# A change to a kernel

A Trainium2 kernel in Tile. Each change is traced through the code before it is run; then its result is given, and at the end why.

## The inputs

From the reference program:

~~~python
D_MODEL = 1024
BATCH = 1
SEQ = 512
DEPTH = 2
DEC_BATCH = 8
DEC_SEQ = 1
PAST_LEN = 4096
PAGE_SIZE = 128
N_AB = (DEPTH + 1) // 2
N_C = DEPTH // 2
D_S5 = D_MODEL // 2
S5_GROUP = 16
S5_GROUPS = D_S5 // S5_GROUP
S5_STATE = 64
D_HG = D_MODEL // 2
HG_DK = 128
HG_HEADS = D_HG // HG_DK
HG_DV = D_HG // HG_HEADS
HG_CHUNK = 16
D_AB_IN = D_S5 + 4 * D_HG
D_CONF = D_MODEL
CONF_W = 31
N_MEM = 256
X_HEADS = 4
X_HEAD_DIM = D_MODEL // X_HEADS
D_FF = ((8 * D_MODEL // 3 + 127) // 128) * 128
FFN_W = 3
EPS = 1e-6
N_NORMS = 7
NG_MIX_PRE, NG_MIX_POST, NG_X_PRE, NG_X_POST, NG_FFN_PRE, NG_FFN_POST, NG_MEM = range(N_NORMS)
kernel_name = 'hybrid_s5_hgrn2_conformer_decoder_step'
~~~

The reference program's inputs, by name, type and shape:

~~~text
x_prompt: float32 [1, 512, 1024]
x_sample: float32 [8, 1, 1024]
cache_mem_k: float32 [2, 8, 256, 4, 256]
cache_mem_v: float32 [2, 8, 256, 4, 256]
state_s5_re: float32 [1, 8, 32, 64]
state_s5_im: float32 [1, 8, 32, 64]
state_hgrn: float32 [1, 8, 4, 128, 128]
state_conf: float32 [1, 8, 30, 1024]
state_ffn: float32 [2, 8, 2, 2816]
mem_prompt: float32 [1, 256, 1024]
norm_gains: float32 [2, 7, 1024]
w_ab_in: float32 [1, 1024, 2560]
w_ab_out: float32 [1, 1024, 1024]
s5_lambda_re: float32 [1, 32, 64]
s5_lambda_im: float32 [1, 32, 64]
s5_b_re: float32 [1, 32, 64, 16]
s5_b_im: float32 [1, 32, 64, 16]
s5_c_re: float32 [1, 32, 16, 64]
s5_c_im: float32 [1, 32, 16, 64]
s5_d: float32 [1, 512]
s5_log_dt: float32 [1, 32]
s5_w_glu: float32 [1, 512, 512]
s5_b_glu: float32 [1, 512]
hg_lb_logits: float32 [1, 512]
hg_gnorm: float32 [1, 512]
w_conf_in: float32 [1, 1024, 2048]
conf_dw: float32 [1, 31, 1024]
conf_dw_b: float32 [1, 1024]
conf_ln_g: float32 [1, 1024]
conf_ln_b: float32 [1, 1024]
w_conf_out: float32 [1, 1024, 1024]
w_xq: float32 [2, 1024, 1024]
w_xk: float32 [2, 1024, 1024]
w_xv: float32 [2, 1024, 1024]
w_xo: float32 [2, 1024, 1024]
w_ffn_in: float32 [2, 1024, 5632]
ffn_dw: float32 [2, 3, 2816]
ffn_dw_b: float32 [2, 2816]
w_ffn_out: float32 [2, 2816, 1024]
~~~

## The kernel

This version passes the check below. Parts that the changes do not touch are left out, as marked.

~~~python
import math
from contextlib import ExitStack
import numpy as np
import concourse.bass as bass
import concourse.tile as tile
from concourse import mybir
F32 = mybir.dt.float32
F32R = mybir.dt.float32r
I32 = mybir.dt.int32
AF = mybir.ActivationFunctionType
ALU = mybir.AluOpType
AX = mybir.AxisListType
PSUM = bass.MemoryType.PSUM
DRAM = bass.MemoryType.DRAM
P = 128
D = 1024
KC = D // P
LP = 512
NB = 8
NT = LP + NB
HALVES = ((256, 0, 256), (512, 256, 264))
DEPTH = 2
NM = 256
XH = 4
NFF = 22
THIRDS = ((0, 8), (8, 15), (15, 22))
QUARTERS = ((0, 6), (6, 12), (12, 17), (17, 22))
CW = 31
EPS = 1e-6
NG = 32
# ... lines 31 to 34 left out
HH = 4
G_MIX_PRE, G_MIX_POST, G_X_PRE, G_X_POST, G_FFN_PRE, G_FFN_POST, G_MEM = range(7)
_col = [0]
def _cols(n):
    a = _col[0]
    _col[0] += n
    return a
PC_G = _cols(DEPTH * 7 * KC)
PC_D = _cols(4)
PC_BG = _cols(4)
PC_LB = _cols(4)
PC_GN = _cols(4)
PC_CW = _cols(CW * KC)
PC_CB = _cols(KC)
PC_LG = _cols(KC)
PC_LNB = _cols(KC)
PC_FW = _cols(DEPTH * 3 * NFF)
PC_FB = _cols(DEPTH * NFF)
NPAR = _col[0]
_col[0] = 0
S_LR, S_LI, S_DT = _cols(16), _cols(16), _cols(16)
S_BR, S_BI, S_CR, S_CI = _cols(256), _cols(256), _cols(256), _cols(256)
S_H0 = _cols(256)
NS5P = _col[0]
NCONST = 256 + 128 + 8 + 1
NSLAB = 37
def trunk(ctx, tc, I, O, dbg=None):
    nc = tc.nc
    V, A, G, T = nc.vector, nc.scalar, nc.gpsimd, nc.tensor
    const = ctx.enter_context(tc.tile_pool(name="const", bufs=1))
    xres = ctx.enter_context(tc.tile_pool(name="xres", bufs=1))
    slabs = ctx.enter_context(tc.tile_pool(name="slabs", bufs=NSLAB))
    wpool = ctx.enter_context(tc.tile_pool(name="wpool", bufs=3))
    small = ctx.enter_context(tc.tile_pool(name="small", bufs=4))
    psA = ctx.enter_context(tc.tile_pool(name="psA", bufs=3, space=PSUM))
    psB = ctx.enter_context(tc.tile_pool(name="psB", bufs=2, space=PSUM))
    def slab(name, dt=F32, n=NT):
        return slabs.tile([P, n], dt, tag="slab", name=name)
    def pa(name):
        return psA.tile([P, 1024], F32, tag="pa", name=name)
    def pb(name):
        return psB.tile([P, 512], F32, tag="pb", name=name)
    def act(out, in_, f, **kw):
        A.activation(out, in_, f, **kw)
    def tt(e, out, a, b, op):
        e.tensor_tensor(out, a, b, op=op)
    def stt(out, in0, s, in1, op0, op1):
        V.scalar_tensor_tensor(out, in0, s, in1, op0=op0, op1=op1)
    def ts(e, out, in0, s1, s2, op0, op1=None):
        if op1 is None:
            e.tensor_scalar(out, in0, s1, None, op0=op0)
        else:
            e.tensor_scalar(out, in0, s1, s2, op0=op0, op1=op1)
    MUL, ADD, SUB = ALU.mult, ALU.add, ALU.subtract
    def f32(t):
        return t.bitcast(F32)
    par = const.tile([P, NPAR], F32, name="par")
    cst = const.tile([P, NCONST], F32, name="cst")
    nc.sync.dma_start(par, I["par"])
    nc.sync.dma_start(cst, I["cst"])
    ident = cst[:, 0:128]
# ... lines 96 to 99 left out
    x = [xres.tile([P, NT], F32, name=f"x{c}") for c in range(KC)]
    def gain(l, kind, c):
        a = PC_G + (l * 7 + kind) * KC + c
        return par[:, a:a + 1]
    def pcol(base, c):
        return par[:, base + c:base + c + 1]
    def load_w(src, lo_eng=None, nk=KC, n=P):
        raw = wpool.tile([P, nk, n], F32, tag="wraw", name="wraw", bufs=4)
        nc.sync.dma_start(raw, src)
        hi = wpool.tile([P, nk, n], F32R, tag="whi", name="whi")
        lo = wpool.tile([P, nk, n], F32R, tag="wlo", name="wlo")
        act(hi, raw, AF.Copy)
        tt(lo_eng or V, lo, raw, f32(hi), SUB)
        return hi, lo
    def mm(ps, w, acts, last=True, first=True):
        wh, wl = w
        n = len(acts)
        for k, (hi, lo) in enumerate(acts):
            for i, (a, b) in enumerate(((wh, hi), (wh, lo), (wl, hi))):
                for o, c0, m in HALVES:
                    T.matmul(ps[:, o:o + m], a[:, k, :], b[:, c0:c0 + m],
                             start=first and k == 0 and i == 0,
                             stop=last and k == n - 1 and i == 2)
        return ps[:, 256:256 + NT]
    def mm_multi(pss, ws, acts):
        for k in range(len(acts)):
            for ps, w in zip(pss, ws):
                mm(ps, (w[0][:, k:k + 1], w[1][:, k:k + 1]), acts[k:k + 1], first=k == 0, last=k == len(acts) - 1)
        return [ps[:, 256:256 + NT] for ps in pss]
    def column_sums(accs):
        out = []
        for _, c0, n in HALVES:
            b = pb("pcs")
            for i, a in enumerate(accs):
                T.matmul(b[:, :n], ones, a[:, c0:c0 + n], start=i == 0, stop=i == len(accs) - 1)
            out.append((b[:, :n], slice(c0, c0 + n)))
        return out
    def rstd(accs, n):
        y, s_ = slab("rstd"), slab("rs")
        for ps, cs_ in column_sums(accs):
            act(y[:, cs_], ps, AF.Abs_reciprocal_sqrt, scale=1.0 / n, bias=eps)
            act(s_[:, cs_], y[:, cs_], AF.Square, scale=math.sqrt(0.5 / n))
            stt(s_[:, cs_], ps, n * EPS, s_[:, cs_], ADD, MUL)
            V.scalar_tensor_tensor(y[:, cs_], s_[:, cs_], 1.5, y[:, cs_], op0=SUB, op1=MUL, reverse0=True)
        return y
    class Sum:
        def __init__(self, n, engines=None):
            self.n, self.i, self.acc, self.engines = n, 0, {}, engines
        def add(self, sq):
            i = self.i
            self.i += 1
            if self.engines is None:
                e = "last" if i == self.n - 1 else G
            else:
                e = self.engines[i % len(self.engines)]
            if e in self.acc:
                tt(e, self.acc[e], self.acc[e], sq, ADD)
            else:
                self.acc[e] = sq
        def parts(self):
            return list(self.acc.values())
    def split(src, g, name, lo_eng=None):
        hi = slab(name + "h", F32R)
        lo = slab(name + "l", F32R)
        if g is None:
            act(hi, src, AF.Copy)
            tt(lo_eng or V, lo, src, f32(hi), SUB)
        else:
            act(hi, src, AF.Copy, scale=g)
            stt(lo, src, g, f32(hi), MUL, SUB)
        return hi, lo
    def norm_parts(l, kind):
        s = Sum(KC, (V, G))
        xs = []
        def piece(c):
            xs.append(split(x[c], gain(l, kind, c), "xn"))
        def rest():
            for c in range(KC):
                sq = slab("sq")
                act(sq, x[c], AF.Square)
                s.add(sq)
            return rstd(s.parts(), D)
        return xs, piece, rest
    def project_first(xs, n, load):
        ws = [load(i) for i in range(n)]
        return mm_multi([pa("pf") for _ in range(n)], ws, xs)
    def out_proj(w_of, acts, l, kind, lo_eng=None, first=()):
        s = Sum(KC)
        ys = []
        for n in range(KC):
            ps = first[n] if n < len(first) else mm(pa("po"), load_w(w_of(n), lo_eng), acts)
            sq = slab("sqy")
            act(sq, ps, AF.Square)
            y = slab("y")
            act(y, ps, AF.Copy, scale=gain(l, kind, n))
            s.add(sq)
            ys.append((y, None))
        return ys, s.parts()
    def boundary(ys, accs, l2=None, kind2=None):
        rp = rstd(accs, D)
        if l2 is not None:
            xs, piece, rest = norm_parts(l2, kind2)
        for c in range(KC):
            t = slab("t")
            y, g = ys[c]
            if g is None:
                tt(V, t, y, rp, MUL)
            else:
                stt(t, y, g, rp, MUL, MUL)
            tt(V if c < 2 else G, x[c], x[c], t, ADD)
            if l2 is not None:
                piece(c)
            else:
                nc.sync.dma_start(O["yT"][:, c, :], x[c])
        if l2 is not None:
            return xs, rest
    def mixer0():
        for c in range(KC):
            nc.sync.dma_start(x[c], I["xT"][:, c, :])
        xs, piece, rest = norm_parts(0, G_MIX_PRE)
        for c in range(KC):
            piece(c)
        def perm(ap):
            return ap.rearrange("p (s k) -> p k s", s=TS5)
        def nat(ap):
            return ap.rearrange("p (k s) -> p k s", s=TS5)
        ya = [None] * 4
        yb = [None] * 4
        with ExitStack() as es:
            s5 = es.enter_context(tc.tile_pool(name="s5", bufs=1))
            dram = es.enter_context(tc.tile_pool(name="s5d", bufs=1, space=DRAM))
            us = []
            def in_u(ps):
                u = slab("u")
                tt(V, perm(u[:, :LP])[:, 0:32, :], nat(ps[:, 0:256]), nat(r[:, 0:256]), MUL)
                tt(V, perm(u[:, :LP])[:, 32:64, :], nat(ps[:, 256:512]), nat(r[:, 256:512]), MUL)
                tt(V, u[:, LP:], ps[:, 512:520], r[:, LP:], MUL)
                us.append(u)
            sp = s5.tile([P, NS5P], F32, name="sp")
            nc.sync.dma_start(sp, I["s5p"])
            PW = s5.tile([P, 2, 9, 16], F32, name="PW")
            PA = s5.tile([P, 2, 9, 16], F32, name="PA")
            PR = s5.tile([P, 2, 16, 8], F32, name="PR")
            PO = s5.tile([P, 2, 16, 8], F32, name="PO")
            BB = s5.tile([P, 2, 16, 16], F32, name="BB")
            pt_ = [s5.tile([P, 16], F32, name=f"pt{i}") for i in range(8)]
            cm1 = s5.tile([P, 4, 16], F32, name="cm1")
            cm2 = s5.tile([P, 4, 16], F32, name="cm2")
            def cmul(e, o_r, o_i, a_r, a_i, b_r, b_i, t1, t2):
                tt(e, t1, a_r, b_r, MUL)
                tt(e, t2, a_i, b_i, MUL)
                tt(e, o_r, t1, t2, SUB)
                tt(e, t1, a_r, b_i, MUL)
                tt(e, t2, a_i, b_r, MUL)
                tt(e, o_i, t1, t2, ADD)
            def powers(W):
                for n in (1, 2, 4):
                    bc = [W[:, i, n, :][:, None, :].to_broadcast([P, n, 16]) for i in range(2)]
                    cmul(V, W[:, 0, n + 1:2 * n + 1, :], W[:, 1, n + 1:2 * n + 1, :],
                         W[:, 0, 1:n + 1, :], W[:, 1, 1:n + 1, :], bc[0], bc[1],
                         cm1[:, :n, :], cm2[:, :n, :])
            def s5_powers():
                lr, li, ldt = sp[:, S_LR:S_LR + 16], sp[:, S_LI:S_LI + 16], sp[:, S_DT:S_DT + 16]
                dt, mag, th, n, q, z, den, w = pt_
                act(dt, ldt, AF.Exp)
                tt(V, mag, lr, dt, MUL)
                act(mag, mag, AF.Exp)
                tt(V, th, li, dt, MUL)
                big = 12582912.0
                ts(V, n, th, 1.0 / (2 * math.pi), big, MUL, ADD)
# ... lines 270 to 272 left out
                c3 = float(np.float32(2 * math.pi - c1 - c2))
                stt(th, n, -c1, th, MUL, ADD)
                stt(th, n, -c2, th, MUL, ADD)
                stt(th, n, -c3, th, MUL, ADD)
                pi_f = float(np.nextafter(np.float32(math.pi), np.float32(0)))
                ts(V, th, th, pi_f, -pi_f, ALU.min, ALU.max)
# ... lines 279 to 305 left out
                def v(o):
                    return sp[:, o:o + 256].rearrange("p (j c) -> p j c", c=16)
                b1 = s5.tile([P, 16, 16], F32, tag="sop", name="b1", bufs=6)
                b2 = s5.tile([P, 16, 16], F32, tag="sop", name="b2", bufs=6)
# ... lines 310 to 319 left out
            def s5_ops(hf):
                j0 = hf * 8
                js = slice(j0, j0 + 8)
                X = [s5.tile([P, 8, 8, 16], F32, tag="sop", name=f"X{i}", bufs=6) for i in range(2)]
                E = [s5.tile([P, 8, 8, 16], F32, tag="sop", name=f"E{i}", bufs=6) for i in range(2)]
# ... lines 325 to 328 left out
                def cv(o):
                    return sp[:, o:o + 256].rearrange("p (j c) -> p j c", c=16)[:, js, None, :].to_broadcast(full)
                cr, nci = cv(S_CR), cv(S_CI)
                t = s5.tile([P, 8, 8, 16], F32, tag="sop", name="tX", bufs=6)
# ... lines 333 to 338 left out
                t = s5.tile([P, 8, 8, 16], F32, tag="sop", name="tE", bufs=6)
# ... lines 340 to 345 left out
                M = [s5.tile([P, 8, P], F32, tag="sop", name=f"M{i}", bufs=6) for i in range(2)]
# ... lines 347 to 361 left out
                KT = s5.tile([P, 256], F32, tag="KT", name="KT", bufs=1)
# ... lines 363 to 365 left out
                TP = s5.tile([P, 16, 8, 16], F32, tag="TP", name="TP", bufs=1)
# ... lines 367 to 375 left out
            ud = dram.tile([512, NT], F32, name="ud")
            yd = dram.tile([512, NT], F32, name="yd")
            Us = {}
            def s5_u(hf):
                U = s5.tile([P, 16, U5], F32, tag="U", name="U", bufs=1)
# ... lines 381 to 383 left out
                for q in range(2):
# ... lines 385 to 388 left out
                    for s_ in range(TS5):
                        nc.sync.dma_start(U[16 * s_:16 * s_ + 16, gs, NB:NB + NK5],
                                          blk[:, :, s_ * NK5:(s_ + 1) * NK5])
                    nc.sync.dma_start(U[112:128, gs, 0:NB], blk[:, :, LP:NT])
                    nc.sync.dma_start(U[0:16, gs, NB + NK5:U5], blk[:, :, LP:NT])
            def s5_scan(hf):
                M, E, TP = ops[hf]
                U = Us[hf]
                j0 = hf * 8
                js = slice(j0, j0 + 8)
                W = s5.tile([P, 2, 8, 64], F32, tag="WY", name="W", bufs=1)
                Ws = s5.tile([P, 2, 8, NB], F32, tag="Ws", name="Ws", bufs=1)
# ... lines 401 to 418 left out
                nai = s5.tile([P, 8], F32, tag="nai", name="nai", bufs=2)
                ts(V, nai, a8i, -1.0, None, MUL)
                t1 = s5.tile([P, 2, 8, 8], F32, tag="t1", name="t1", bufs=2)
                t2 = s5.tile([P, 2, 8, 8], F32, tag="t2", name="t2", bufs=2)
# ... lines 423 to 429 left out
                B = s5.tile([P, 2, 9, 8], F32, tag="Bs", name="Bs", bufs=2)
# ... lines 431 to 433 left out
                nbi = s5.tile([P, 8], F32, tag="nbi", name="nbi", bufs=2)
# ... lines 435 to 443 left out
                Hs = s5.tile([P, 2, 8, H5], F32, tag="Hs", name="Hs", bufs=1)
# ... lines 445 to 448 left out
                for i, e in ((0, V), (1, G)):
                    m = [s5.tile([P, 7, 8, 8], F32, tag=f"sm{i}{k}", name=f"m{i}{k}") for k in range(2)]
                    tt(e, m[0], Pv[0], Bv[i], MUL)
                    tt(e, m[1], Pv[1], Bv[1 - i], MUL)
                    tt(e, m[0], m[0], m[1], ADD if i else SUB)
                    e.tensor_copy(Hv[:, i, 0], B[:, i, 0:8, :].rearrange("p b j -> p j b"))
                    for q in range(1, 8):
# ... lines 456 to 459 left out
                sh = s5.tile([P, 2, 8, NB], F32, tag="shs", name="shs", bufs=2)
# ... lines 461 to 463 left out
                Y = s5.tile([P, 16, H5], F32, tag="WY", name="Y", bufs=1)
# ... lines 465 to 472 left out
                        T.matmul(o, TP[:, g].rearrange("p t c -> p (t c)"), U[:, g, NB:U5], start=True, stop=False)
                        for i in range(2):
                            T.matmul(o, E[i][g2 * 64:g2 * 64 + 64, j].rearrange("p t c -> p (t c)"),
                                     Hs[g2 * 64:g2 * 64 + 64, i, j, :], start=False, stop=i == 1)
                    for b in range(2):
                        act(Y[:, gq * 8 + b:gq * 8 + 8:2, :], pv[:, b], AF.Copy)
                blk = yd[hf * 256:hf * 256 + 256, :].rearrange("(g c) n -> c g n", c=16)
                for t in range(TS5):
                    nc.sync.dma_start(blk[:, :, t * NK5:(t + 1) * NK5], Y[16 * t:16 * t + 16, :, 0:NK5])
                nc.sync.dma_start(blk[:, :, LP:NT], Y[0:16, :, NK5:H5])
            zs = []
            def s5_out(c):
                y = slab("y5")
                nc.sync.dma_start(y, yd[c * P:(c + 1) * P, :])
                stt(y, us[c], pcol(PC_D, c), y, MUL, ADD)
                act(y, y, AF.Gelu_apprx_tanh)
                zs.append(y)
            def s5_glu(n):
                ps = mm(pa("pg"), load_w(I["w_glu"][n], nk=4), zsp)
                g = slab("g5")
                act(g, ps, AF.Sigmoid, bias=pcol(PC_BG, n))
                tt(V, g, g, zs[n], MUL)
                hi = slab("yah", F32R)
                lo = slab("yal", F32R)
                act(nat(hi[:, :LP]), perm(g[:, :LP]), AF.Copy)
                act(hi[:, LP:], g[:, LP:], AF.Copy)
                tt(V, nat(lo[:, :LP]), perm(g[:, :LP]), nat(f32(hi[:, :LP])), SUB)
                tt(V, lo[:, LP:], g[:, LP:], f32(hi[:, LP:]), SUB)
                ya[n] = (hi, lo)
            lbt = const.tile([P, 4, 4], F32, name="lbt")
            def lower_bound():
                lg = par[:, PC_LB:PC_LB + 4]
                m_, e_, lb, om = (lbt[:, i] for i in range(4))
                ts(V, m_, lg, 1.0, None, MUL)
                tt(V, e_, lg, m_, SUB)
                act(e_, e_, AF.Exp)
                V.reciprocal(m_, e_)
                tt(V, e_, e_, m_, MUL)
                tt(V, lb, e_, e_, SUB)
                ts(V, om, lb, -1.0, 1.0, MUL, ADD)
            hz = {}
            def proj(h):
                def one(n, name):
                    ps = mm(pa("ph"), load_w(I["w_ab_in"][n]), xs)
                    z = slab(name)
                    tt(V, z, ps, r, MUL)
                    return z
                q = one(4 + h, "hq")
                t = slab("hs")
                act(t, q, AF.Sigmoid)
                tt(G, q, q, t, MUL)
                f = one(8 + h, "hf")
                act(f, f, AF.Sigmoid)
                ts(G, f, f, lbt[:, 3, h:h + 1], lbt[:, 2, h:h + 1], MUL, ADD)
                v = one(12 + h, "hv")
                og = one(16 + h, "hg")
                act(og, og, AF.Sigmoid)
                hz[h] = (q, f, v, og)
            pu = project_first(xs, 3, lambda n: load_w(I["w_ab_in"][n]))
            r = rest()
            for n in range(3):
                in_u(pu[n])
            s5_powers()
            lower_bound()
            ps = mm(pa("pu"), load_w(I["w_ab_in"][3]), xs)
            in_u(ps)
            s5_u(0)
            s5_ops(0)
            proj(0)
            s5_scan(0)
            s5_u(1)
            s5_ops(1)
            proj(1)
            s5_scan(1)
            proj(2)
            for c in range(4):
                s5_out(c)
            proj(3)
        with ExitStack() as es:
            hg = es.enter_context(tc.tile_pool(name="hg", bufs=1))
            mk = hg.tile([P, 4, P], I32, name="mk")
            nc.sync.dma_start(mk, I["hmask"])
            HS = range(HH)
            def hslab(name, n=LP):
                return hg.tile([P, n], F32, tag="hsl", name=name, bufs=22)
            S0, kvs = {}, {}
            k, vt, Q, att, F, S, o = {}, {}, {}, {}, {}, {}, {}
            for h in HS:
                q, f, v, og = hz[h]
                k[h] = slab("hk")
                ts(G, k[h], f, -1.0, 1.0, MUL, ADD)
                S0[h] = hg.tile([P, NB, P], F32, tag="S0", name="S0", bufs=2)
                nc.sync.dma_start(S0[h], I["hgS"][:, h])
                pt = pb("pvt")
                for c in range(4):
                    T.transpose(pt[:, c * P:(c + 1) * P], v[:, c * P:(c + 1) * P], ident)
                vt[h] = hslab("vt")
                act(vt[h], pt, AF.Copy)
                Q[h] = hslab("hQ")
                tt(V, Q[h], q[:, :LP], f[:, :LP], MUL)
                att[h] = hslab("hatt")
                F[h] = f[:, :LP]
            def ch(c):
                return slice(c * P, (c + 1) * P)
            def scores(h, ps, qq):
                for c in range(4):
                    T.matmul(ps[:, ch(c)], k[h][:, ch(c)], qq[:, ch(c)], start=True, stop=True)
            def v4(t):
                return t.rearrange("p (c n) -> p c n", c=4)
            for h in HS:
                ps = pb("pat")
                scores(h, ps, hz[h][0])
                tt(V, v4(att[h]), v4(ps), ident[:, None, :].to_broadcast([P, 4, P]), MUL)
            ftile = [hg.tile([P, 512], F32, tag="F", name="F", bufs=4) for h in HS]
            fo = 0
            far = {}
            for lev in range(7):
                hh = 1 << lev
                nb = LP // (2 * hh)
                for h in HS:
# ... lines 593 to 595 left out
                    elif lev == 3:
# ... lines 597 to 599 left out
                        scores(h, ps, Q[h])
                    else:
                        ps = far[h]
                        for c in range(4):
# ... lines 604 to 618 left out
                    F[h] = Fn
                fo += nb
            for h in HS:
                pt = pb("pkt")
                for c in range(4):
                    T.transpose(pt[:, ch(c)], k[h][:, ch(c)], ident)
                kt = hslab("kt")
                act(kt, pt, AF.Copy)
                pkv = pb("pkv")
                for c in range(4):
                    T.matmul(pkv[:, ch(c)], kt[:, ch(c)], vt[h][:, ch(c)], start=True, stop=True)
                S[h] = hslab("hS")
                act(S[h][:, 0:P], pkv[:, 0:P], AF.Copy)
                for c in range(1, 4):
                    stt(S[h][:, ch(c)], S[h][:, ch(c - 1)], F[h][:, c:c + 1], pkv[:, ch(c)], MUL, ADD)
                nc.sync.dma_start(O["p_hgrn"][:, h, :], S[h][:, 3 * P:])
            for h in HS:
                po = pb("pho")
                for c in range(4):
                    T.matmul(po[:, ch(c)], vt[h][:, ch(c)], att[h][:, ch(c)], start=True, stop=c == 0)
                    if c:
                        T.matmul(po[:, ch(c)], S[h][:, ch(c - 1)], Q[h][:, ch(c)], start=False, stop=True)
                o[h] = slab("ho")
                act(o[h][:, :LP], po, AF.Copy)
            for h in HS:
                q, f, v, og = hz[h]
                ptk = pb("pst")
                T.transpose(ptk[0:NB, 0:P], k[h][:, LP:NT], ident)
                T.transpose(ptk[0:NB, P:2 * P], v[:, LP:NT], ident)
                kvs = hg.tile([NB, 2 * P], F32, tag="kvs", name="kvs", bufs=2)
                act(kvs, ptk[0:NB, 0:2 * P], AF.Copy)
                vd = hg.tile([NB, NB, P], F32, tag="vd", name="vd", bufs=1)
                tt(G, vd, kvs[:, None, P:2 * P].to_broadcast([NB, NB, P]),
                   bmask[0:NB, :, None].to_broadcast([NB, NB, P]), MUL)
                tt(G, S0[h], S0[h], f[:, LP:NT, None].to_broadcast([P, NB, P]), MUL)
                pkv2 = pa("pkv2")
                for b in range(2):
                    T.matmul(pkv2[:, b * 512:(b + 1) * 512], kvs[:, 0:P],
                             vd[:, b * 4:b * 4 + 4, :].rearrange("p b n -> p (b n)"), start=True, stop=True)
                S0f = S0[h].rearrange("p b n -> p (b n)")
                tt(V, S0f, S0f, pkv2, ADD)
                nc.sync.dma_start(O["s_hgrn"][:, h], S0[h])
                pos = pb("phs")
                for b in range(NB):
                    T.matmul(pos[:, b:b + 1], S0[h][:, b, :], q[:, LP + b:LP + b + 1], start=True, stop=True)
                act(o[h][:, LP:], pos[:, :NB], AF.Copy)
            for h in HS:
                sq = slab("hsq")
                act(sq, o[h], AF.Square)
                rp = rstd([sq], P)
                stt(o[h], o[h], pcol(PC_GN, h), rp, MUL, MUL)
                tt(G, o[h], o[h], hz[h][3], MUL)
                yb[h] = split(o[h], None, "yb")
            zsp = [split(z, None, "z") for z in zs]
            for n in range(4):
                s5_glu(n)
            mem_norm()
            res = out_proj(lambda n: I["w_ab_out"][n], ya + yb, 0, G_MIX_POST)
        return res
    POOL_CONV = (1, 4, 6)
    def mixer1(xs, rest):
        l = 1
        with ExitStack() as es:
            cf = es.enter_context(tc.tile_pool(name="cf", bufs=1))
            hist = cf.tile([P, KC, CW - 1, NB], F32, name="chist")
            nc.sync.dma_start(hist, I["stc"])
            nc.sync.dma_start(O["s_conf"][:, :, 0:CW - 2, :], hist[:, :, 1:, :])
            cw = par[:, PC_CW:PC_CW + CW * KC].rearrange("p (c j) -> p c j", j=CW)
            hs = cf.tile([P, KC, NB], F32, name="chs")
            def ext(name, n=NT):
                return cf.tile([P, n], F32, tag="cx", name=name, bufs=11)
            us, cs = [], []
            ssum = Sum(KC, (V, G))
            csum = Sum(KC, (V, G))
            def gate(n, pg, pu):
                g = slab("cg")
                tt(V, g, pg, r, MUL)
                act(g, g, AF.Sigmoid)
                u = slab("cu")
                tt(V, u, pu, r, MUL)
                tt(V, u, u, g, MUL)
                nc.sync.dma_start(O["p_conf"][:, n, :], u[:, LP - (CW - 1):LP])
                nc.sync.dma_start(O["s_conf"][:, n, CW - 2, :], u[:, LP:])
                us.append(u)
            def conv(n):
                u = us[n]
                c = ext("cc")
                act(c, u, AF.Identity, scale=cw[:, n, CW - 1:CW], bias=pcol(PC_CB, n))
                tt(V, c[:, LP:], c[:, LP:], hs[:, n, :], ADD)
                for d in range(1, CW):
                    w = cw[:, n, CW - 1 - d:CW - d]
                    if n in POOL_CONV:
                        t = ext("ct", LP)
                        act(t[:, d:], u[:, 0:LP - d], AF.Copy, scale=w)
                        tt(G, c[:, d:LP], c[:, d:LP], t[:, d:], ADD)
                    else:
                        stt(c[:, d:LP], u[:, 0:LP - d], w, c[:, d:LP], MUL, ADD)
                cs.append(c)
            wl = lambda n: load_w(I["w_conf_in"][n])
            p0 = project_first(xs, 2, lambda i: wl((KC, 0)[i]))
            r = rest()
            gate(0, *p0)
            tt(G, hist, hist, cw[:, :, 0:CW - 1, None].to_broadcast([P, KC, CW - 1, NB]), MUL)
            V.tensor_reduce(hs, hist.rearrange("p c j b -> p c b j"), axis=AX.X, op=ADD)
            conv(0)
            for n in range(1, KC):
# ... lines 725 to 734 left out
            for ps, cs_ in column_sums(csum.parts()):
                m = slab("cmu")
                act(m[:, cs_], ps, AF.Copy, scale=1.0 / D)
                mu.append((m, cs_))
            for n in range(KC):
                for m, cs_ in mu:
                    tt(V, cs[n][:, cs_], cs[n][:, cs_], m[:, cs_], SUB)
                sq = slab("csq")
                act(sq, cs[n], AF.Square)
                ssum.add(sq)
            rp = rstd(ssum.parts(), D)
            acts = []
            for n in range(KC):
                tt(V, cs[n], cs[n], rp, MUL)
                z = slab("cz")
                act(z, cs[n], AF.Silu, scale=pcol(PC_LG, n), bias=pcol(PC_LNB, n))
                acts.append(split(z, None, "cz"))
            ps = project_first(acts, 3, lambda n: load_w(I["w_conf_out"][n]))
            res = out_proj(lambda n: I["w_conf_out"][n], acts, l, G_MIX_POST, first=ps)
        return kv, res
    mrs = []
    def mem_norm():
        acc = slab("macc", n=512)
        for c in range(0, KC, 2):
            mt = slab("mt", n=512)
            nc.sync.dma_start(mt.rearrange("p (c n) -> p c n", c=2), I["memT"][:, c:c + 2, :])
            if c == 0:
                act(acc, mt, AF.Square)
            else:
                act(mt, mt, AF.Square)
                tt(G, acc, acc, mt, ADD)
        tt(V, acc[:, :NM], acc[:, :NM], acc[:, NM:], ADD)
        pm = pb("pms")
        T.matmul(pm[:, :NM], ones, acc[:, :NM], start=True, stop=True)
        y, s_ = slab("mr", n=NM), slab("ms", n=NM)
        act(y, pm[:, :NM], AF.Abs_reciprocal_sqrt, scale=1.0 / D, bias=eps)
        act(s_, y, AF.Square, scale=math.sqrt(0.5 / D))
        stt(s_, pm[:, :NM], D * EPS, s_, ADD, MUL)
        ms = const.tile([P, NM], F32, name="mrs")
        V.scalar_tensor_tensor(ms, s_, 1.5, y, op0=SUB, op1=MUL, reverse0=True)
        mrs.append(ms)
    def mem_split(l):
        out = []
        for c in range(0, KC, 2):
# ... lines 779 to 783 left out
            for i in range(2):
                ci = slice(i * NM, (i + 1) * NM)
                act(mh[:, ci], mt[:, ci], AF.Copy, scale=gain(l, G_MEM, c + i))
                stt(ml[:, ci], mt[:, ci], gain(l, G_MEM, c + i), f32(mh[:, ci]), MUL, SUB)
                out.append((mh[:, ci], ml[:, ci]))
        return out
    def memory_k(l):
        m = mem_split(l)
        Kh = kvp.tile([P, KC, NM], F32R, tag="Kh", name="Kh")
        Kl = kvp.tile([P, KC, NM], F32R, tag="Kl", name="Kl")
# ... lines 794 to 805 left out
    def memory_v(l):
        m = mem_split(l)
        Vh = kvp.tile([P, 2, D], F32R, tag="Vh", name="Vh")
        Vl = kvp.tile([P, 2, D], F32R, tag="Vl", name="Vl")
# ... lines 810 to 816 left out
                    for mt_ in range(2):
                        ms = slice(mt_ * P, mt_ * P + P)
                        for i, (a, b) in enumerate(((mh, wh), (ml, wh), (mh, wl))):
                            T.matmul(ps[:, mt_ * 512:mt_ * 512 + 512], a[:, ms], b[:, k2, :],
                                     start=k == 0 and i == 0, stop=k == KC - 1 and i == 2)
            for mt_ in range(2):
                vf = slab("vf", n=512)
                pv = ps[:, mt_ * 512:mt_ * 512 + 512]
                cs_ = slice(nh * 512, nh * 512 + 512)
                act(Vh[:, mt_, cs_], pv, AF.Copy)
                act(vf, pv, AF.Copy)
                tt(V, Vl[:, mt_, cs_], pv, f32(Vh[:, mt_, cs_]), SUB)
                nc.sync.dma_start(O["mem_v"][l, mt_, :, cs_], vf)
        return Vh, Vl
    def attention(xs, rest, l, kv, ap):
        (Kh, Kl), (Vh, Vl) = kv
        qs = []
        pss = []
        def query(n, ps):
            h = n // 2
            q = slab("q")
            tt(V, q, ps, r, MUL)
            qs.append(split(q, None, "q"))
            qm = ap.tile([P, NB * 32], F32, tag="qm", name="qm", bufs=3)
            G.memset(qm, 0.0)
            G.tensor_copy(qm[:, h:h + 97:32], q[:, LP:LP + 4])
            G.tensor_copy(qm[:, 132 + h:229 + h:32], q[:, LP + 4:])
            if n == 0:
                pss.append(pb("pss"))
            for bq in range(2):
                ck = wpool.tile([P, 4, NM], F32, tag="wraw", name="ck", bufs=4)
                nc.sync.dma_start(ck, I["cK"][l, n, bq])
                for i in range(4):
                    b = bq * 4 + i
                    T.matmul(pss[0][32 * i:32 * i + 32, :NM], qm[:, b * 32:b * 32 + 32], ck[:, i, :],
                             start=n == 0 and bq == 0, stop=n == KC - 1 and bq == 1, tile_position=(0, 32 * i))
        def s_softmax():
            ps = pss[0][:, :NM]
            st = small.tile([P, 4], F32, tag="sst", name="sst")
            V.tensor_reduce(st[:, 0:1], ps, axis=AX.X, op=ALU.max)
            ts(V, st[:, 1:2], st[:, 0:1], -1.0 / 16, None, MUL)
            p = ap.tile([P, NM], F32, tag="sp", name="sp")
            act(p, ps, AF.Exp, scale=1.0 / 16, bias=st[:, 1:2], accum_out=st[:, 2:3])
            V.reciprocal(st[:, 3:4], st[:, 2:3])
            ts(V, p, p, st[:, 3:4], None, MUL)
            pt = pb("pspt")
            for mt_ in range(2):
                T.transpose(pt[:, mt_ * P:mt_ * P + P], p[:, mt_ * P:mt_ * P + P], ident)
            pm = ap.tile([P, 2, XH, NB * 32], F32, tag="pm", name="pm")
            G.memset(pm, 0.0)
            for mt_ in range(2):
                src = pt[:, mt_ * P:mt_ * P + P].rearrange("p (i n) -> p n i", n=32)
                for bq in range(2):
                    V.tensor_copy(pm[:, mt_, :, bq * 132:bq * 132 + 100:33], src[:, bq * 4:bq * 4 + 4, :])
            return pm
        def s_values(b, pm, pso):
            for mt_ in range(2):
                cv = wpool.tile([P, D], F32, tag="wraw", name="cv", bufs=4)
                nc.sync.dma_start(cv, I["cV"][l, b, mt_ * P:mt_ * P + P, :])
                for h in range(XH):
                    T.matmul(pso[32 * h:32 * h + 32, :NM], pm[:, mt_, h, b * 32:b * 32 + 32],
                             cv[:, h * NM:(h + 1) * NM], start=b == 0 and mt_ == 0, stop=b == NB - 1 and mt_ == 1,
                             tile_position=(0, 32 * h))
        def s_finish(pso):
            o = ap.tile([P, NM], F32, tag="sp", name="so")
            act(o, pso[:, :NM], AF.Copy)
            pt = pb("psot")
            for dc in range(2):
                T.transpose(pt[:, dc * P:dc * P + P], o[:, dc * P:dc * P + P], ident)
            for h in range(XH):
                for dc in range(2):
                    src = pt[:, dc * P + 32 * h:dc * P + 32 * h + NB]
                    act(oh[2 * h + dc][:, LP:], src, AF.Copy)
                    tt(V, ol[2 * h + dc][:, LP:], src, f32(oh[2 * h + dc][:, LP:]), SUB)
        def p_scores(lt, PTh, PTl, half):
            ls = slice(lt * P, lt * P + P)
            ps = pa("psc")
            for h in range(XH):
                for dc in range(2):
                    qh, ql = qs[2 * h + dc]
                    for i, (a, b) in enumerate(((qh, Kh), (ql, Kh), (qh, Kl))):
                        T.matmul(ps[:, h * NM:(h + 1) * NM], a[:, ls], b[:, 2 * h + dc, :],
                                 start=dc == 0 and i == 0, stop=dc == 1 and i == 2)
            st = small.tile([P, 16], F32, tag="pst", name="pst")
            V.tensor_reduce(st[:, 0:4], ps.rearrange("p (h m) -> p h m", h=XH), axis=AX.X, op=ALU.max)
            ts(V, st[:, 4:8], st[:, 0:4], -1.0 / 16, None, MUL)
            p = ap.tile([P, XH, NM], F32, tag="pp", name="pp", bufs=2)
# ... lines 904 to 917 left out
        def p_values(pair, PTh, PTl):
            ls = slice(pair * 256, pair * 256 + 256)
            for hp in range(2):
                ps = pa("pvo")
                for h2 in range(2):
                    h = hp * 2 + h2
                    for dc in range(2):
                        cs_ = slice(h * NM + dc * P, h * NM + dc * P + P)
                        o = (h2 * 2 + dc) * 256
                        for mt_ in range(2):
                            for i, (a, b) in enumerate(((Vh, PTh), (Vl, PTh), (Vh, PTl))):
                                T.matmul(ps[:, o:o + 256], a[:, mt_, cs_], b[:, 2 * h + mt_, :],
                                         start=mt_ == 0 and i == 0, stop=mt_ == 1 and i == 2)
                for q in range(4):
                    c = hp * 4 + q
                    act(oh[c][:, ls], ps[:, q * 256:q * 256 + 256], AF.Copy)
                    tt(V, ol[c][:, ls], ps[:, q * 256:q * 256 + 256], f32(oh[c][:, ls]), SUB)
        wq = lambda n: load_w(I["w_xq"][l, n])
        p0 = project_first(xs, 3, wq)
        r = rest()
        for n in range(KC):
            query(n, p0[n] if n < 3 else mm(pa("pq"), wq(n), xs))
        oh = [slab("oh", F32R) for _ in range(KC)]
        ol = [slab("ol", F32R) for _ in range(KC)]
        pm = s_softmax()
        pso = pb("pso")
        for pair in range(2):
            PT = [ap.tile([P, 8, 256], F32R, tag=f"PT{i}", name=f"PT{i}") for i in range(2)]
            for half in range(2):
                p_scores(pair * 2 + half, *PT, half)
                for b in range(2):
                    s_values(pair * 4 + half * 2 + b, pm, pso)
            p_values(pair, *PT)
        s_finish(pso)
        return out_proj(lambda n: I["w_xo"][l, n], list(zip(oh, ol)), l, G_X_POST)
    def ffn(xs, rest, l, groups, extra):
        with ExitStack() as es:
            fp = es.enter_context(tc.tile_pool(name="ffn", bufs=1))
            st = fp.tile([P, 2, NFF, NB], F32, name="fst")
            nc.sync.dma_start(st, I["stf"][:, l])
            nc.sync.dma_start(O["s_ffn0"][:, l], st[:, 1])
            hist = fp.tile([P, NFF, NB], F32, name="fhist")
            h2 = fp.tile([P, NFF, NB], F32, name="fh2")
            fw = par[:, PC_FW + l * 66:PC_FW + (l + 1) * 66].rearrange("p (j f) -> p j f", j=3)
            def hist_ops():
                tt(G, hist, st[:, 0], fw[:, 0, :, None].to_broadcast([P, NFF, NB]), MUL)
                tt(G, h2, st[:, 1], fw[:, 1, :, None].to_broadcast([P, NFF, NB]), MUL)
                tt(G, hist, hist, h2, ADD)
            tail = fp.tile([P, NFF, 10], F32, name="ftail")
            ys = [None] * KC
            s = Sum(KC)
            wi = lambda f: load_w(I["w_ffn_in"][l, f], G)
            def branch(f, pa_, pb_):
                a = slab("fa")
# ... lines 972 to 974 left out
                act(c, a, AF.Identity, scale=fw[:, 2, f:f + 1], bias=pcol(PC_FB + l * NFF, f))
                stt(c[:, 1:LP], a[:, 0:LP - 1], fw[:, 1, f:f + 1], c[:, 1:LP], MUL, ADD)
                stt(c[:, 2:LP], a[:, 0:LP - 2], fw[:, 0, f:f + 1], c[:, 2:LP], MUL, ADD)
                tt(V, c[:, LP:], c[:, LP:], hist[:, f, :], ADD)
                act(c, c, AF.Gelu_apprx_tanh)
                tt(G, c, c, r, MUL)
                tt(V, c, c, pb_() if callable(pb_) else pb_, MUL)
                hi = fp.tile([P, NT], F32R, tag="h", name="hhi", bufs=extra)
                lo = fp.tile([P, NT], F32R, tag="h", name="hlo", bufs=extra)
                act(hi, c, AF.Copy)
                tt(V, lo, c, f32(hi), SUB)
                return hi, lo
            for ti, (f0, f1) in enumerate(groups):
                hs = []
                for f in range(f0, f1):
                    if f == 0:
                        p0 = project_first(xs, 2, lambda i: wi((0, NFF)[i]))
                        r = rest()
                        hist_ops()
                        hs.append(branch(0, *p0))
                    else:
                        pa_ = mm(pa("pfa"), wi(f), xs)
                        pb_ = mm(pa("pfb"), wi(NFF + f), xs)
                        hs.append(branch(f, pa_, pb_))
                for n in range(KC):
                    ps = mm(pa("pfo"), load_w(I["w_ffn_out"][l, n, :, f0:f1, :], nk=f1 - f0), hs)
                    if ti == 0:
                        ys[n] = slab("fy")
                        act(ys[n], ps, AF.Copy)
                    else:
                        tt(V, ys[n], ys[n], ps, ADD)
                    if ti == len(groups) - 1:
                        sq = slab("sqy")
                        act(sq, ys[n], AF.Square)
                        s.add(sq)
            nc.sync.dma_start(O["ffn_t"][:, l], tail)
        return [(ys[n], gain(l, G_FFN_POST, n)) for n in range(KC)], s.parts()
    res = mixer0()
    kvp = ctx.enter_context(tc.tile_pool(name="kvp", bufs=1))
    xs, rest = boundary(*res, 0, G_X_PRE)
    kv = memory_k(0), memory_v(0)
    with tc.tile_pool(name="attn0", bufs=1) as ap:
# ... lines 1017 to 1022 left out
    with tc.tile_pool(name="attn1", bufs=1) as ap:
# ... lines 1024 to 1027 left out
def _blocks(w):
    k, n = w.shape
    return np.ascontiguousarray(w.reshape(k // P, P, n // P, P).transpose(2, 1, 0, 3))
def _pack(a):
    return a.reshape(-1, P).T
def _inputs(inp):
    f = {k: np.asarray(v) for k, v in inp.items()}
    r = {}
    x = np.concatenate([f["x_prompt"].reshape(LP, D), f["x_sample"].reshape(NB, D)], 0)
    r["xT"] = np.ascontiguousarray(x.T.reshape(KC, P, NT).transpose(1, 0, 2))
    r["memT"] = np.ascontiguousarray(f["mem_prompt"][0].T.reshape(KC, P, NM).transpose(1, 0, 2))
    r["par"] = np.ascontiguousarray(np.concatenate([
# ... lines 1040 to 1044 left out
    def gp(a):
        return a.reshape((16, P) + a.shape[2:])
    lr, li = gp(f["s5_lambda_re"][0]).T, gp(f["s5_lambda_im"][0]).T
    ldt = gp(np.broadcast_to(f["s5_log_dt"][0][:, None], (NG, 64))).T
    def bp(a):
        return gp(a).transpose(1, 0, 2).reshape(P, 256)
    cr, ci = f["s5_c_re"][0].transpose(0, 2, 1), f["s5_c_im"][0].transpose(0, 2, 1)
    def hp(a):
        return gp(a.transpose(1, 2, 0)).transpose(1, 0, 2).reshape(P, P)
# ... lines 1054 to 1083 left out
_OUTS = {
    "yT": (P, KC, NT), "p_s5": (P, 2, 16), "s_s5": (P, 2, 16, NB), "p_hgrn": (P, HH, P),
    "s_hgrn": (P, HH, NB, P), "p_conf": (P, KC, CW - 1), "s_conf": (P, KC, CW - 1, NB),
    "ffn_t": (P, DEPTH, NFF, 10), "s_ffn0": (P, DEPTH, NFF, NB),
    "mem_k": (DEPTH, P, KC, NM), "mem_v": (DEPTH, 2, P, D),
}
def _build(nc, arrays, dbg=None):
    I = {k: nc.dram_tensor(k, v.shape, mybir.dt.from_np(v.dtype), kind="ExternalInput").ap()
         for k, v in arrays.items()}
    O = {k: nc.dram_tensor("o_" + k, s, F32, kind="ExternalOutput").ap() for k, s in _OUTS.items()}
    with tile.TileContext(nc, schedule_with_timeline_sim=True) as tc, ExitStack() as ctx:
        trunk(ctx, tc, I, O, dbg)
def _results(g):
    y = g["yT"].transpose(1, 0, 2).reshape(D, NT).T
    p5 = g["p_s5"].transpose(1, 2, 0).reshape(2, 1, 1, NG, 64)
    s5 = g["s_s5"].transpose(1, 3, 2, 0).reshape(2, 1, NB, NG, 64)
# ... lines 1100 to 1112 left out
def kernel(**inputs):
    import concourse.bacc as bacc
    from concourse.bass_utils import run_bass_kernel_spmd
    nc = bacc.Bacc("TRN2", target_bir_lowering=False, num_devices=1)
    arrays = _inputs(inputs)
    _build(nc, arrays)
    r = run_bass_kernel_spmd(nc, [arrays], core_ids=[0])
    return _results({k: r.results[0]["o_" + k] for k in _OUTS})
~~~

## The check

Each version is built for the chip and then run in the instruction-level simulator with its race detector on. The run must end, and the outputs must be finite and agree with the reference within bounds. A version can fail by a data race, a semaphore race, a deadlock, NaN or inf, wrong values, a read of memory that it has not written, or a refusal by the build. The simulator fills memory that was never written with NaN and refuses most reads of bytes that still belong to an earlier tile. Tile gives a tile its slot at its first write; tiles of one tag take their slots in the order in which the code first writes them, while other ready work may be reordered; a deadlock over slots is found when the kernel is built. The race detector takes semaphore waits and drains, with what follows from them, as order. Queue order serves between TensorE's matmuls and transposes, except in the row-tile case below; on another engine it does not order a compute instruction's write after an earlier compute instruction's read, whatever the distance. It also counts as data races, when nothing orders them, two engines on one PSUM bank and 32-partition quadrant, reads included; two matmuls from different row tiles of one tiling mode into one bank and quadrant; and two Pool instructions in which different Q7 cores both read or both write the same 16 partitions, the cores being counted from each operand's start partition. A wait on an engine's compute instruction covers its earlier compute instructions. Most reads of SBUF or PSUM bytes last written under another tensor's name are refused, padding included.

## Change 1, to the kernel above

~~~diff
--- before.py
+++ after.py
@@ -57,7 +57,7 @@
 S_H0 = _cols(256)
 NS5P = _col[0]
 NCONST = 256 + 128 + 8 + 1
-NSLAB = 37
+NSLAB = 21
 def trunk(ctx, tc, I, O, dbg=None):
     nc = tc.nc
     V, A, G, T = nc.vector, nc.scalar, nc.gpsimd, nc.tensor
@@ -70,6 +70,8 @@
     psB = ctx.enter_context(tc.tile_pool(name="psB", bufs=2, space=PSUM))
     def slab(name, dt=F32, n=NT):
         return slabs.tile([P, n], dt, tag="slab", name=name)
+    def xslab(name):
+        return slabs.tile([P, NT], F32R, tag="xn", name=name, bufs=16)
     def pa(name):
         return psA.tile([P, 1024], F32, tag="pa", name=name)
     def pb(name):
@@ -158,9 +160,9 @@
                 self.acc[e] = sq
         def parts(self):
             return list(self.acc.values())
-    def split(src, g, name, lo_eng=None):
-        hi = slab(name + "h", F32R)
-        lo = slab(name + "l", F32R)
+    def split(src, g, name, lo_eng=None, into=None):
+        new = xslab if into is None else into
+        hi, lo = new(name + "h"), new(name + "l")
         if g is None:
             act(hi, src, AF.Copy)
             tt(lo_eng or V, lo, src, f32(hi), SUB)
@@ -200,13 +202,12 @@
         if l2 is not None:
             xs, piece, rest = norm_parts(l2, kind2)
         for c in range(KC):
-            t = slab("t")
             y, g = ys[c]
             if g is None:
-                tt(V, t, y, rp, MUL)
+                tt(V, y, y, rp, MUL)
             else:
-                stt(t, y, g, rp, MUL, MUL)
-            tt(V if c < 2 else G, x[c], x[c], t, ADD)
+                stt(y, y, g, rp, MUL, MUL)
+            tt(V if c < 2 else G, x[c], x[c], y, ADD)
             if l2 is not None:
                 piece(c)
             else:
@@ -492,8 +493,7 @@
                 g = slab("g5")
                 act(g, ps, AF.Sigmoid, bias=pcol(PC_BG, n))
                 tt(V, g, g, zs[n], MUL)
-                hi = slab("yah", F32R)
-                lo = slab("yal", F32R)
+                hi, lo = xslab("yah"), xslab("yal")
                 act(nat(hi[:, :LP]), perm(g[:, :LP]), AF.Copy)
                 act(hi[:, LP:], g[:, LP:], AF.Copy)
                 tt(V, nat(lo[:, :LP]), perm(g[:, :LP]), nat(f32(hi[:, :LP])), SUB)
@@ -518,9 +518,7 @@
                     tt(V, z, ps, r, MUL)
                     return z
                 q = one(4 + h, "hq")
-                t = slab("hs")
-                act(t, q, AF.Sigmoid)
-                tt(G, q, q, t, MUL)
+                act(q, q, AF.Silu)
                 f = one(8 + h, "hf")
                 act(f, f, AF.Sigmoid)
                 ts(G, f, f, lbt[:, 3, h:h + 1], lbt[:, 2, h:h + 1], MUL, ADD)
@@ -669,7 +667,7 @@
                 stt(o[h], o[h], pcol(PC_GN, h), rp, MUL, MUL)
                 tt(G, o[h], o[h], hz[h][3], MUL)
                 yb[h] = split(o[h], None, "yb")
-            zsp = [split(z, None, "z") for z in zs]
+            zsp = [split(z, None, "z", into=lambda n: slab(n, F32R)) for z in zs]
             for n in range(4):
                 s5_glu(n)
             mem_norm()
@@ -836,7 +834,7 @@
             h = n // 2
             q = slab("q")
             tt(V, q, ps, r, MUL)
-            qs.append(split(q, None, "q"))
+            qs.append(split(q, None, "q", into=lambda n: slab(n, F32R)))
             qm = ap.tile([P, NB * 32], F32, tag="qm", name="qm", bufs=3)
             G.memset(qm, 0.0)
             G.tensor_copy(qm[:, h:h + 97:32], q[:, LP:LP + 4])
@@ -937,8 +935,8 @@
         r = rest()
         for n in range(KC):
             query(n, p0[n] if n < 3 else mm(pa("pq"), wq(n), xs))
-        oh = [slab("oh", F32R) for _ in range(KC)]
-        ol = [slab("ol", F32R) for _ in range(KC)]
+        oh = [xslab("oh") for _ in range(KC)]
+        ol = [xslab("ol") for _ in range(KC)]
         pm = s_softmax()
         pso = pb("pso")
         for pair in range(2):
~~~

### Trace

1. The diff, hunk by hunk.
- `NSLAB` 37 → 21: tag "slab" of pool `slabs` has 21 slots.
- New `xslab`: tag "xn" in the same pool, `[P, NT]` F32R, `bufs=16`.
- `split` takes `hi`, `lo` from "xn" unless `into` is given. This moves the "xn", "yb" and "cz" pairs.
- `boundary` drops slab `t` and scales `y` in place.
- `s5_glu`: `yah`, `yal` move to "xn".
- `proj` drops slab `hs`; `act(q, q, AF.Silu)` replaces a Sigmoid and a GpSimd multiply.
- `zsp` stays on "slab" through `into`: 8 tiles.
- `qs` in `query` stays on "slab": 16 tiles.
- `oh`, `ol` move to "xn": 16 tiles.

2. Space. A full tile is 520 × 4 = 2080 B per partition in both tags. The slot count was 37 and is now 21 + 16 = 37, so the pool total is unchanged. What changes is that a free "xn" slot can no longer serve a "slab" tile.

3. Tag "slab" in `mixer0` up to `proj(2)`. The 16 `xs` halves fill "xn" and take nothing from "slab". `rest()` holds two accumulators, passing `sq` tiles and the pair `rstd`/`rs`; only `r` survives. The count then runs:
- `r`: 1.
- four `in_u` calls append `u` to `us`: 5.
- `proj(0)` keeps `hz[0] = (q, f, v, og)`: 9.
- `proj(1)`: 13.
- `proj(2)`: 17.

4. `s5_out` and `proj(3)`. For c = 0, `y = slab("y5")` makes 18, and `stt(y, us[c], pcol(PC_D, c), y, MUL, ADD)` is the last printed read of `us[0]`, which returns the count to 17. The same holds for c = 1, 2, 3. The live set is now `r`, 12 `hz` tiles and 4 `zs`. `proj(3)` adds hq 18, hf 19, hv 20, hg 21. The last of these is written by `tt(V, z, ps, r, MUL)`, which still reads `r`; 21 slots are exactly enough. After it `r` is released and 20 remain: 16 `hz` tiles and 4 `zs`.

5. The `hg` block, first loop. Each h runs `k[h] = slab("hk")` and `ts(G, k[h], f, -1.0, 1.0, MUL, ADD)`. h = 0 takes slot 21. h = 1, 2, 3 need three more. In the passing version the 16 `xs` slots of the same tag came free after `proj(3)`, so 24 tiles sat inside 37. Now those freed slots belong to "xn". Can three of the 21 holders be released before `k[3]` is written?

6. The order on tag "pb". The code writes `pvt` for h = 0..3, then `pat` for h = 0..3, and only later `pkt`, `pkv`, `pho`, `pst`, `phs` and `pcs`. `pat` for head h is first written by `scores`, `T.matmul(ps[:, ch(c)], k[h][:, ch(c)], qq[:, ch(c)], ...)`, which reads `k[h]`. Tiles of one tag are first written in code order, so every `pst` and `phs` comes after `pat` of h = 3, and hence after `k[3]` has a slot.

7. The holders, one group at a time.
- `q` (4): read by `T.matmul(pos[:, b:b + 1], S0[h][:, b, :], q[:, LP + b:LP + b + 1], ...)` into `phs`. Held past `k[3]`.
- `v` (4): read by `T.transpose(ptk[0:NB, P:2 * P], v[:, LP:NT], ident)` into `pst`. Held.
- `k[h]`: read by `T.transpose(ptk[0:NB, 0:P], k[h][:, LP:NT], ident)` into `pst`. Held.
- `og` (4): read by `tt(G, o[h], o[h], hz[h][3], MUL)`, where `o[h] = slab("ho")` is later than `hk` in the tag order. Held.
- `zs` (4): read by `split(z, None, "z", into=...)`, whose outputs are "slab" tiles later than `hk`, and by `s5_glu`. Held.
- `f` (4): see the next step.

8. The `f` tiles. The readers of `F[h] = f[:, :LP]` in the level loop are left out, so take the case most favourable to the kernel: they do not hold `f`. The printed late reader is `tt(G, S0[h], S0[h], f[:, LP:NT, None].to_broadcast(...), MUL)`, which needs `S0[h]`. Tag "S0" has `bufs=2`, so `S0[0]` and `S0[1]` load, and `f` of heads 0 and 1 could be released early. That gives `k[1]` the slot of f0 and `k[2]` the slot of f1. `k[3]` needs f2's slot, since f3 is its own input. f2 waits for `S0[2]`, which waits for the release of an earlier `S0`, whose readers include the `phs` matmuls. By step 6 those wait for `k[3]`. The best case frees two slots where three are needed.

9. The cycle: `k[3]` waits for a "slab" slot, each remaining holder waits for a "pb" tile or a "slab" tile ordered behind `k[3]`, and those wait for `k[3]`. If the left-out lines hold `f` longer, the stop comes at `k[1]` or `k[2]` instead. No reordering of ready work opens it, and a deadlock over slots is found when the kernel is built.

10. Tag "xn". `xs` (16) is last read in `proj(3)`. Then `yb` takes 8 and `ya` takes 8, which makes 16, all read by `out_proj`. `piece(c)` in `boundary` follows `rstd(accs, D)`, which depends on all eight `mm` calls, so those slots are free by then. In `attention`, `oh`/`ol` are written after the last `mm(pa("pq"), wq(n), xs)`. In `mixer1` the "cz" pairs follow the convolution that consumes `xs`, though part of that loop is left out. The printed lines close no cycle on this tag.

11. Tag "slab" in `attention`. At n = 7, `r`, `q` and 16 `qs` halves give 18, within 21. `qs` is last read in `p_scores`, before the eight `y` tiles of `out_proj` arrive.

12. In-place `boundary`. `tt(V, y, y, rp, MUL)` or `stt(y, y, g, rp, MUL, MUL)` reads and writes the same elements of an F32 SBUF tile that `act(y, ps, AF.Copy, ...)` or the ffn sum wrote. In ffn, `act(sq, ys[n], AF.Square)` reads `ys[n]` earlier, and `rp` depends on that square, so the overwrite follows the read. `y` has no reader after the add into `x[c]`.

13. `act(q, q, AF.Silu)`. Silu is q · sigmoid(q), the value the removed pair computed, and it is in the list of activation functions on the Trainium skill page "ScalarE: Activation LUTs". The removed GpSimd multiply ordered only `q` and `t`; readers of `q` now depend on the activation through Tile's tracking of that tile.

14. Weighing. Steps 10 to 13 close, and space is unchanged. Steps 5 to 9 show 24 "slab" tiles wanted against 21 slots in the `hg` block of `mixer0`, with at most two early releases, on every schedule. This is met at build time, ahead of anything the simulator could report. The forecast is a deadlock over "slab" slots at the `hk` tiles.

Verdict before the run: it deadlocks (chance of passing: 2 in 100).

### Result

The version deadlocked.

~~~text
DeadlockException: Deadlock detected!
Tile S0_2204 (needed by I-2205, InstDMACopy from kernel.py::563) is waiting for a slot of tag 'S0' (without tag= or offset=, a tile's tag is its name) of pool 'hg' (bufs=2); all of that tag's slots are held by S0_2176, S0_2190.
Tile whi_2979 (needed by I-2981, InstActivation from kernel.py::80) is waiting for a slot of tag 'whi' (without tag= or offset=, a tile's tag is its name) of pool 'wpool' (bufs=3); all of that tag's slots are held by whi_2859, whi_2899, whi_2939.
Tile hk_2188 (needed by I-2189, InstTensorScalarPtr from kernel.py::89) is waiting for a slot of tag 'slab' of pool 'slabs' (bufs=21); all of that tag's slots are held by hf_1343, hf_1800, hf_2048, hf_773, hg_1459, hg_1916, hg_2164, hg_889, hk_2174, hq_1285, hq_1742, hq_1990, hq_715, hv_1402, hv_1859, hv_2107, hv_832, y5_1919, y5_1923, y5_1927, y5_1931.
Tile wraw_3222 (needed by I-3223, InstDMACopy from kernel.py::110) is waiting for a slot of tag 'wraw' (without tag= or offset=, a tile's tag is its name) of pool 'wpool' (bufs=4); all of that tag's slots are held by wraw_2977, wraw_3043, wraw_3102, wraw_3162.
If the tiles on a line above must be live at the same time, raise bufs= for their tag or give some of them another tag.
  line 1116, in kernel: _build(nc, arrays)
  line 1092, in _build: with tile.TileContext(nc, schedule_with_timeline_sim=True) as tc, ExitStack() as ctx:
~~~

## Trying a fix

Steps 5 to 9 found it: hk_2188 is k[1]; the 21 "slab" holders are four each of hf, hg, hq, hv and y5, plus hk_2174, k[0]. S0_2204, whi_2979 and wraw_3222 wait behind it. The idle "xn" slots can hold k and likewise o.

~~~diff
--- before.py
+++ after.py
@@ -71,6 +71,6 @@
     def slab(name, dt=F32, n=NT):
         return slabs.tile([P, n], dt, tag="slab", name=name)
-    def xslab(name):
-        return slabs.tile([P, NT], F32R, tag="xn", name=name, bufs=16)
+    def xslab(name, dt=F32R):
+        return slabs.tile([P, NT], dt, tag="xn", name=name, bufs=16)
     def pa(name):
         return psA.tile([P, 1024], F32, tag="pa", name=name)
@@ -558,5 +558,5 @@
             for h in HS:
                 q, f, v, og = hz[h]
-                k[h] = slab("hk")
+                k[h] = xslab("hk", F32)
                 ts(G, k[h], f, -1.0, 1.0, MUL, ADD)
                 S0[h] = hg.tile([P, NB, P], F32, tag="S0", name="S0", bufs=2)
@@ -637,5 +637,5 @@
                     if c:
                         T.matmul(po[:, ch(c)], S[h][:, ch(c - 1)], Q[h][:, ch(c)], start=False, stop=True)
-                o[h] = slab("ho")
+                o[h] = xslab("ho", F32)
                 act(o[h][:, :LP], po, AF.Copy)
             for h in HS:
~~~

After proj(3), "slab" holds 20 of 21, and "xn" takes four hk and four ho. The pst transposes end k before yb; four ho plus eight yb make 12, and each o ends at its split before ya completes 16. Slot counts and sizes stay 21 + 16. Released q, f and v tiles serve rstd and zsp. Left-out "slab" users, especially in the level loop and mixer1, remain the main risk, but seem likely to fit. Chance of passing: 84 in 100.

The patched version passed the check.

The run confirms that the build now finds slots for every tile and that the outputs agree; the patched version was not run on a chip. It cures the fault for the check, adds no explicit ordering and gives up no part of the change, though `hk` and `ho` now share "xn" with the halves. It does not prove that `ho` had to move, as neither hunk was run alone. The forecast's fit of the left-out "slab" users was a guess, which the pass bears out.

## Why change 1 failed

The rule comes from the message and the code: a slot returns only after its tile's last read, and a free slot serves only its own tag. The late readers of the holders other than `hf` stand behind tiles first written after the last `hk`; of `hf`, the message shows that all four tiles are still held.

In the passing kernel, the 16 `xs` halves shared the tag and freed their slots after `proj(3)`, so 24 tiles fitted in 37.

On a chip. The build stops while the instructions are being ordered, so no program exists and nothing reaches a chip.

The trace in hindsight. The count in steps 3 to 5 decided it, with steps 6 and 7, which showed from printed lines that the holders other than `hf` are kept past the last `hk`. Step 8 bounded the early `hf` releases at two.

Steps 8 and 9 left open how long `f` is held, since its readers in the level loop are left out. The message settles this: all four `hf` tiles still hold slots, so the stop comes at `k[1]`, not `k[3]`. The "cz" part of step 10 also rested on left-out lines. The patched version keeps the changes of steps 11 to 13 unaltered and adds two names to "xn". Its run shows no second fault.

To carry over. When one pool tag is split in two with the same slot total, recount the peak of live tiles for each tag separately, above all just after a large group is released: its freed slots no longer serve the other tag.
